# A change to a kernel

A Trainium2 kernel in Tile. Each change is traced through the code before it is run; then its result is given, and at the end why.

## The inputs

From the reference program:

~~~python
D_MODEL = 1024
BATCH = 1
SEQ = 256
DEPTH = 2
N_BRANCH = 4
W_BRANCH = 256
NORM_EPS = 1e-6
S5_GROUP = 16
S5_GROUPS = W_BRANCH // S5_GROUP
S5_STATE = 64
ATT_HEADS = 4
ATT_DIM = W_BRANCH // ATT_HEADS
IDX_HEADS = 4
IDX_DIM = 32
TOPK_MAX = 256
Q_BLOCK = 128
ROPE_THETA = 10000.0
RG_BLOCKS = 4
RG_BDIM = W_BRANCH // RG_BLOCKS
RG_C = 8.0
CONV_WIDTH = 4
RW_HEADS = 4
RW_DIM = W_BRANCH // RW_HEADS
RW_DECAY_LORA = 32
RW_A_LORA = 32
RW_GATE_LORA = 64
RW_GN_EPS = 64e-5
RW_WIDTHS = (W_BRANCH, W_BRANCH, W_BRANCH, RW_DECAY_LORA, RW_A_LORA, RW_GATE_LORA)
RW_COLS = 3 * W_BRANCH + RW_DECAY_LORA + RW_A_LORA + RW_GATE_LORA
IN_WIDTHS = (W_BRANCH,
             W_BRANCH, W_BRANCH, W_BRANCH,
             IDX_HEADS * IDX_DIM, IDX_DIM, IDX_HEADS,
             W_BRANCH, W_BRANCH,
             RW_COLS)
D_IN = 6 * W_BRANCH + IDX_HEADS * IDX_DIM + IDX_DIM + IDX_HEADS + RW_COLS
N_EXPERTS = 16
N_GROUPS = 4
EXP_PER_GROUP = N_EXPERTS // N_GROUPS
TOP_K = 2
~~~

## The kernel

This version passes the check below. Parts that the changes do not touch are left out, as marked.

~~~python
import math
from contextlib import ExitStack
import numpy as np
import concourse.bass as bass
import concourse.tile as tile
from concourse import mybir
from concourse.bass import ds
F32 = mybir.dt.float32
BF16 = mybir.dt.bfloat16
I32 = mybir.dt.int32
F32R = mybir.dt.float32r
AF = mybir.ActivationFunctionType
OP = mybir.AluOpType
AX = mybir.AxisListType
ET = mybir.EngineType
P = 128
L, D, T = 2, 1024, 256
W = 256
KT = D // P
NE, NPAIR, DE = 16, 8, 512
# ... lines 21 to 27 stand in the diff
PSB = dict(acc=3, mx=2, rw=3)
TM = (164, 256, 256, 256)
ROUND = 12582912.0
BIG, TINY = 1.0e30, 2.0 ** -126
MASKED = -3.0e38
TAKEN = -3.4e38
COLS = [("mix_g", 8), ("ffn_g", 8), ("gate_b", 32), ("lam_re", 8), ("lam_im", 8), ("log_step", 8),
# ... lines 35 to 50 left out
def emit(tc, I, out):
    with ExitStack() as ctx:
        _emit(ctx, tc, I, out)
def flat(ap):
    n = len(ap.shape)
    if n == 2:
        return ap
    names = " ".join("abcd"[: n - 1])
    return ap.rearrange(f"p {names} -> p ({names})")
def bc(ap, shape):
    return ap.to_broadcast(list(shape))
class Pages:
    def __init__(self, pool, name, n):
        self.tiles = [pool.tile([P, 2048], F32, tag=f"{name}{i}", name=f"{name}{i}") for i in range(n)]
        self.free_pages = list(range(n))
        self.slots = []
        self.used = {}
        self.owner = {}
    def page(self):
        i = self.free_pages.pop(0)
        return i
    def take(self, shape, dt=F32):
        n = 1
        for d in shape[1:]:
            n *= d
        k = (n + 511) // 512
        if k > 2:
            i = self.page()
            raw, own = self.tiles[i][:, 0:n], (i, None)
        else:
            got = None
            if k == 1:
                if not self.slots:
                    i = self.page()
                    self.used[i] = 0
                    self.slots += [(i, j) for j in range(4)]
                got = self.slots.pop(0)
            else:
                for q in self.slots:
                    if q[1] % 2 == 0 and (q[0], q[1] + 1) in self.slots:
                        got = q
                        self.slots.remove(q)
                        self.slots.remove((q[0], q[1] + 1))
                        break
                if got is None:
                    i = self.page()
                    self.used[i] = 0
                    self.slots += [(i, j) for j in range(2, 4)]
                    got = (i, 0)
            i, j = got
            self.used[i] += k
            raw, own = self.tiles[i][:, 512 * j:512 * j + n], (i, (j, k))
        if dt != F32:
            raw = raw.bitcast(dt)
            assert raw.shape[1] == n
        ap = raw
        if len(shape) > 2:
            names = "abcde"[: len(shape) - 1]
            ap = raw.rearrange(f"p ({' '.join(names)}) -> p {' '.join(names)}", **dict(zip(names, shape[1:])))
        self.owner[id(ap)] = (ap, own)
        return ap
    def free(self, *aps):
        for ap in aps:
            _, (i, s) = self.owner.pop(id(ap))
            if s is None:
# ... lines 116 to 119 left out
            self.used[i] -= k
            if not self.used[i]:
                self.slots = [q for q in self.slots if q[0] != i]
                self.free_pages.append(i)
def _emit(ctx, tc, I, out):
    nc = tc.nc
    V, S, G, PE = nc.vector, nc.scalar, nc.gpsimd, nc.tensor
    const = ctx.enter_context(tc.tile_pool(name="const", bufs=1))
    small = ctx.enter_context(tc.tile_pool(name="small", bufs=2))
    psp = ctx.enter_context(tc.tile_pool(name="psp", bufs=1, space=bass.MemoryType.PSUM))
    hH, hL = (const.tile([P, 2048], F32R, tag=n, name=n) for n in ("h_hi", "h_lo"))
    R = Pages(const, "ring", NR)
    M = Pages(const, "page", NM)
    uid = [0]
    def ct(name, shape, dt=F32):
        return const.tile(list(shape), dt, tag=name, name=name)
    def sm(tag, shape, dt=F32, bufs=2):
        uid[0] += 1
        return small.tile(list(shape), dt, tag=tag, name=f"{tag}_{uid[0]}", bufs=bufs)
    def wt(tag):
        uid[0] += 1
        return small.tile([P, 1024], F32R, tag=tag, name=f"{tag}_{uid[0]}", bufs=NW)
    def pt(tag, shape):
# ... lines 143 to 149 stand in the diff
        plan, k, ng, seen = [], 0, len(groups), [0] * 4
        for c in PLAN:
            if c.isdigit():
                plan += adas[k:k + ng] + [("gate", l, seen[int(c)], int(c))]
                k += ng
                seen[int(c)] += 1
            else:
                plan.append(("br", l, "abcd".index(c)))
        return plan
    for kt in range(KT):
        order.append((("ada", 0, 0, kt), I["ada_w"][0, 0, kt], 2048))
        if kt == XAT:
            order.append((("x",), I["x"].rearrange("(a p) d -> p a d", p=P), None))
    for l in range(L):
# ... lines 164 to 167 left out
        for b, n in enumerate(TM):
            order.append((("tm", l, b), I["w_tm"][l, b], KT * n))
        for b in range(3):
            order.append((("fm", l, b), I["w_fm"][l, b], 2048))
        for key in fill_plan(l):
            order.append((key, I[{"br": "branch"}.get(key[0], key[0]) + "_w"][key[1:]], 2048))
        for k2 in range(4):
            order.append((("out", l, k2), I["out_w"][l, k2], 2048))
        for pr in range(NPAIR + 1):
            if pr < NPAIR:
                order.extend((("w13", l, pr, kt), I["w13"][l, pr, kt], 2048) for kt in range(KT))
            if pr:
                order.extend((("w2", l, pr - 1, ft), I["w2"][l, pr - 1, ft], 2048) for ft in range(4))
    def issue():
        key, src, n = order[state["next"]]
        if n is None:
            state["next"] += 1
            t = M.take(list(src.shape))
            nc.sync.dma_start(t, src)
            loaded[key] = (t, M)
            return True
        pages = R if R.free_pages else M if state["wide"] and len(M.free_pages) > state["keep"] else None
        if pages is None:
            return False
        state["next"] += 1
        t = pages.take([P, 2048])
        nc.sync.dma_start(t[:, :n], src[:, :n])
        loaded[key] = (t, pages)
        return True
# ... lines 197 to 203 stand in the diff
    def get(key):
        if key not in loaded:
            ahead()
        return loaded[key][0]
    def done(*keys):
        for key in keys:
            t, pages = loaded.pop(key)
            pages.free(t)
        ahead()
# ... lines 213 to 218 stand in the diff
    for l in range(L):
        c = ct(f"cols{l}", [P, NCOL])
        nc.scalar.dma_start(c, I["cols"][l])
        cols.append(c)
    def col(l, name, i=0, n=1):
        o = COL[name][0] + i
        return cols[l][:, o:o + n]
    pos_i = ct("pos_i", [P, 2], I32)
    nc.scalar.dma_start(pos_i, I["pos"])
    freq = ct("freq", [P, 48])
    nc.scalar.dma_start(freq, row("freq", 48))
    rtb = ct("rtb", [P, NE])
    nc.scalar.dma_start(rtb, row("router_b", NE))
    rtw = ct("rtw", [P, KT, NE])
    nc.scalar.dma_start(rtw, I["router_w"])
    rel = M.take([P, P])
    G.iota(rel, pattern=[[1, P]], base=0, channel_multiplier=-1, allow_small_or_imprecise_dtypes=True)
    identr = ct("identr", [P, P], F32R)
    V.tensor_scalar(identr, rel, 0.0, None, op0=OP.is_equal)
    ident = identr.bitcast(F32)
    before = ct("before", [P, P], BF16)
    V.tensor_scalar(before, rel, 0.0, None, op0=OP.is_gt)
    M.free(rel)
    ones_b = ct("ones_b", [P, P], BF16)
    V.memset(ones_b, 1.0)
    blk1 = ct("blk1", [P, P])
# ... lines 245 to 247 left out
    slots, t = ct("slots", [P, 2 * P], BF16), M.take([P, 2 * P])
    G.iota(t, pattern=[[1, 2 * P]], base=0, channel_multiplier=0, allow_small_or_imprecise_dtypes=True)
# ... lines 250 to 252 left out
    G.iota(ti, pattern=[[1, 64]], base=0, channel_multiplier=0)
    for j in range(2):
        G.iota(si[64 * j:64 * j + 64], pattern=[[0, 64]], base=0, channel_multiplier=1)
    m2 = ct("m2", [P, 2, 64])
    V.tensor_tensor(m2[:, 0], ti, si, OP.is_gt)
    V.tensor_tensor(m2[:, 1], ti, si, OP.is_ge)
    eye = ct("eye", [P, 64])
    V.tensor_tensor(eye, ti, si, OP.is_equal)
    V.tensor_tensor(si, ti, si, OP.bitwise_xor)
    lev = ct("lev", [P, 6, 64], BF16)
    for k in range(6):
        V.tensor_scalar(ti, si, k, None, op0=OP.logical_shift_right)
        V.scalar_tensor_tensor(lev[:, k], ti, 1.0, m2[:, 0], op0=OP.is_equal, op1=OP.mult)
    M.free(si, ti)
    code16 = ct("code16", [P, NE])
    G.iota(code16, pattern=[[-1, NE]], base=NE, channel_multiplier=0, allow_small_or_imprecise_dtypes=True)
    ebase = ct("ebase", [P, NE])
    for e0, b_ in ((0, 32), (8, 96)):
        G.iota(ebase[:, e0:e0 + 8], pattern=[[P, 8]], base=b_, channel_multiplier=0, allow_small_or_imprecise_dtypes=True)
    tie = ct("tie", [P, 4, 4])
# ... lines 273 to 276 left out
    cw_c = ct("cw_c", [P, 1])
# ... lines 278 to 281 left out
        V.tensor_scalar(i, a.bitcast(I32), 1, None, op0=OP.logical_shift_right)
# ... lines 283 to 290 left out
    def rsqrt1(o, a, tag):
        i, t, h = sm(tag + "i", [P, 1], I32), sm(tag + "t", [P, 1]), sm(tag + "h", [P, 1])
        V.tensor_scalar(i, a.bitcast(I32), 1, None, op0=OP.logical_shift_right)
        V.tensor_scalar(h, a, -0.5, None, op0=OP.mult)
        V.tensor_scalar(i, i, -1.0, float(0x5F3759DF), op0=OP.mult, op1=OP.add)
        y = i.bitcast(F32)
        for k in range(3):
            V.tensor_scalar(t, y, y, h, op0=OP.mult, op1=OP.mult)
            nx = o if k == 2 else sm(tag + f"y{k}", [P, 1])
            V.scalar_tensor_tensor(nx, t, 1.5, y, op0=OP.add, op1=OP.mult)
            y = nx
    def mean_square(t, s0, s1, u):
        V.tensor_scalar(u, s0, 1.0 / D, 1e-6, op0=OP.mult, op1=OP.add)
        V.scalar_tensor_tensor(t, s1, 1.0 / D, u, op0=OP.mult, op1=OP.add)
# ... lines 305 to 332 left out
        V.tensor_scalar(q, q, 1.0, None, op0=OP.add)
# ... lines 334 to 369 left out
        V.tensor_scalar(p, p, 1.0, None, op0=OP.add)
        V.tensor_scalar(n, n, 127.0, 8388608.0, op0=OP.add, op1=OP.mult)
# ... lines 372 to 374 left out
    def log1p_twice(o, q, t, s):
        V.tensor_scalar(o, q, 2.0, None, op0=OP.add)
        V.reciprocal(o, o)
        V.tensor_tensor(o, o, q, OP.mult)
        V.tensor_tensor(t, o, o, OP.mult)
        V.tensor_scalar(s, t, 4.0 / 17, 4.0 / 15, op0=OP.mult, op1=OP.add)
        for c in (13, 11, 9, 7, 5, 3):
            V.tensor_tensor(s, s, t, OP.mult)
            V.tensor_scalar(s, s, 4.0 / c, None, op0=OP.add)
# ... lines 384 to 395 stand in the diff
    G.memset(ones_f, 1.0)
    def ada(l, g, kt):
        early = (l, g) in EARLY
        if kt == 0:
            b = M.take([P, 512])
            G.memset(b, 0.0)
            nc.scalar.dma_start(b[0:P:32, :], I["ada_b"][l, g])
            part[l, g] = b, pt("acc", [P, 512]) if early else M.take([P, 2048])
        b, p = part[l, g]
        w = get(("ada", l, g, kt))
        if early:
            for j in range(4):
                PE.matmul(p[32 * j:32 * j + 32, :], csil[:, kt, :], w[:, 512 * j:512 * j + 512],
                          start=kt == 0, stop=kt == KT - 1)
        else:
            for j in range(4):
                js = slice(512 * j, 512 * j + 512)
                if kt == 0:
                    S.activation(p[:, js], w[:, js], AF.Copy, scale=csil[:, kt, 0:1])
                else:
                    V.scalar_tensor_tensor(p[:, js], w[:, js], csil[:, kt, 0:1], p[:, js], op0=OP.mult, op1=OP.add)
        done(("ada", l, g, kt))
        if kt == KT - 1:
            if not early:
                a, p = p, pt("acc", [P, 512])
# ... lines 421 to 432 left out
    def ada_rows(o, r, j0):
        for j in range(2):
            p = pt("mx", [P, 512])
            q = slice(32 * (j0 + j), 32 * (j0 + j) + 1)
            PE.matmul(p, ones_f[q, :], r[q, :], start=True, stop=True)
            S.activation(o[:, 512 * j:512 * j + 512], p, AF.Copy, scale=0.5)
    def mod_values(l, g, r):
        o = ada_cols(r)
        if g < 2:
            sh = sm(f"shift{g}", [P, KT])
            V.tensor_copy(sh, flat(o[:, 2 * g:2 * g + 2, :]))
            mod[l, "shift", g] = sh
        if g != 1:
            sc = sm(f"scale{g}", [P, KT])
            j = 2 if g == 0 else 0
            V.scalar_tensor_tensor(sc, flat(o[:, j:j + 2, :]), 1.0, col(l, "mix_g" if g == 0 else "ffn_g", 0, 8),
                                   op0=OP.add, op1=OP.mult)
            mod[l, "scale", g // 2] = sc
# ... lines 451 to 454 left out
        if g == 2:
            rs, t = sm("rtws", [P, KT, NE], F32, 1), M.take([P, KT, NE])
            V.tensor_tensor(rs, rtw, bc(mod[l, "scale", 1][:, :, None], [P, KT, NE]), OP.mult)
            V.tensor_tensor(t, rtw, bc(mod[l, "shift", 1][:, :, None], [P, KT, NE]), OP.mult)
            p = pt("mx", [P, NE])
            for kt in range(KT):
                PE.matmul(p, ones_f, t[:, kt], start=kt == 0, stop=kt == KT - 1)
# ... lines 462 to 464 left out
            mod[l, "router"] = rs, rb
    def gate_rows(l, i):
        r = mod[l, "rows", i]
        o = M.take([P, 2, 512])
        ada_rows(flat(o), r, 2 * i)
        M.free(r)
        return flat(o), o
    def squares(ss, x, a, f):
        q = M.take([P, 512])
# ... lines 474 to 482 stand in the diff
    def norms(x):
        ss = square_sums()
        for a in range(2):
            for f in range(2):
                squares(ss, x, a, f)
        return [rstd(ss, a) for a in range(2)]
    def modT(x, rs, sc, sh, put):
        def one(kt, o, p):
            if kt % 2:
                S.activation(o, p, AF.Identity, scale=sc[:, kt:kt + 1], bias=sh[:, kt:kt + 1])
# ... lines 493 to 495 left out
        for a in range(2):
            S.activation(xh[a][0], x[:, a, 0:512], AF.Copy, scale=rs[a])
            V.tensor_scalar(xh[a][1], x[:, a, 512:D], rs[a], None, op0=OP.mult)
        for k2 in range(KT // 2):
# ... lines 500 to 507 left out
    def halves(hi, lo, a):
        S.activation(hi, a, AF.Copy)
        V.tensor_tensor(lo, a, hi.bitcast(F32), OP.subtract)
    def modT_halves(x, rs, sc, sh):
        def put(k2, p, one):
# ... lines 513 to 515 left out
            halves(hH[:, 512 * k2:512 * k2 + 512], hL[:, 512 * k2:512 * k2 + 512], flat(t))
            M.free(t)
        modT(x, rs, sc, sh, put)
    def hs(h, kt, a=None):
        return h[:, T * kt:T * kt + T] if a is None else h[:, T * kt + P * a:T * kt + P * a + P]
    def chunks(key, n):
        w = get(key)
        for c in range(2):
            hi, lo = wt("whi"), wt("wlo")
            halves(hi[:, :4 * n], lo[:, :4 * n], w[:, 4 * n * c:4 * n * c + 4 * n])
            if c:
                done(key)
            yield 4 * c, hi, lo
    def three(p, kt, wh, wl, first, last, a=None):
        for i, (w, h) in enumerate(((wh, hH), (wh, hL), (wl, hH))):
            x_ = hs(h, kt, a)
            f = dict(start=first and i == 0, stop=last and i == 2)
            if a is None:
# ... lines 534 to 536 left out
    def feat_steps(p, key, nb):
        n = nb * P
        for k0, hi, lo in chunks(key, n):
            for b in range(nb):
                for k in range(4):
                    q = slice(n * k + P * b, n * k + P * b + P)
                    three(p[:, b], k0 + k, hi[:, q], lo[:, q], b + k0 + k == 0, b + k0 + k == nb - 1 + KT - 1)
                    if k % 2:
                        yield
    def feat_mm(key, nb):
        p = pt("acc", [P, nb, T])
        for _ in feat_steps(p, key, nb):
            pass
        return p
    posf = ct("posf", [P, 2])
# ... lines 552 to 556 left out
    sins, coss = ct("sins", [P, 96 + NS]), ct("coss", [P, 96 + NS])
    rsin, rcos = (t[:, 0:96].rearrange("p (a f) -> p a f", a=2) for t in (sins, coss))
    sn5, cs5 = (t[:, 96:96 + NS].rearrange("p (l j) -> p l j", l=L) for t in (sins, coss))
    s5r = ct("s5r", [P, L, 8])
    s5c = ct("s5c", [P, L, 2, 8])
    rgsp = ct("rgsp", [P, L, 2])
    rghb = ct("rghb", [P, L, 4])
    hgb = ct("hgb", [P, L, 32])
    def prep():
        sh, s3 = [P, NS], [P, L, 8]
        lre, lim, a, b, sn, cs = (sm(f"s5p{k}", s3, F32, 1) for k in range(6))
        ne = NS + 2 * L
        ei, eo = sm("prei", [P, ne], F32, 1), sm("preo", [P, ne], F32, 1)
        lam = sm("prla", [P, 2 * L], F32, 1)
        for l in range(L):
            V.tensor_copy(ei[:, 8 * l:8 * l + 8], col(l, "log_step", 0, 8))
            V.tensor_copy(lam[:, 2 * l:2 * l + 2], col(l, "rg_lam", 0, 2))
            V.tensor_copy(lim[:, l], col(l, "lam_im", 0, 8))
            V.tensor_copy(lre[:, l], col(l, "lam_re", 0, 8))
        V.scalar_tensor_tensor(ei[:, NS:ne], lam, -1.0, lam, op0=OP.mult, op1=OP.min)
        exp_acc(eo, ei, [P, ne])
        st = eo[:, 0:NS].rearrange("p (l j) -> p l j", l=L)
        V.tensor_tensor(ang[:, 96:96 + NS], flat(lim), eo[:, 0:NS], OP.mult)
        V.tensor_tensor(a, lre, st, OP.mult)
        sincos(sins, coss, ang, [P, 96 + NS])
        M.free(ang)
        exp_acc(flat(s5r), flat(a), sh)
        V.tensor_tensor(cs, cs5, s5r, OP.mult)
        V.tensor_scalar(cs, cs, -1.0, None, op0=OP.add)
        V.tensor_tensor(sn, sn5, s5r, OP.mult)
        den, ls = st, ei[:, 0:NS].rearrange("p (l j) -> p l j", l=L)
        V.tensor_tensor(a, lre, lre, OP.mult)
        V.tensor_tensor(b, lim, lim, OP.mult)
        V.tensor_tensor(den, a, b, OP.add)
        V.reciprocal(den, den)
        V.tensor_tensor(a, cs, lre, OP.mult)
        V.tensor_tensor(b, sn, lim, OP.mult)
        V.tensor_tensor(a, a, b, OP.add)
        V.tensor_tensor(a, a, den, OP.mult)
        V.tensor_tensor(b, sn, lre, OP.mult)
        V.tensor_tensor(ls, cs, lim, OP.mult)
        V.tensor_tensor(b, b, ls, OP.subtract)
        V.tensor_tensor(b, b, den, OP.mult)
        for l in range(L):
            V.tensor_copy(s5c[:, l, 0], a[:, l])
            V.tensor_copy(s5c[:, l, 1], b[:, l])
        t1, t2 = sm("prt1", [P, 2 * L], F32, 1), sm("prt2", [P, 2 * L], F32, 1)
        log1p_twice(flat(rgsp), eo[:, NS:ne], t1, t2)
        V.tensor_scalar(lam, lam, -2.0, 0.0, op0=OP.mult, op1=OP.max)
        V.tensor_tensor(flat(rgsp), flat(rgsp), lam, OP.add)
        for l in range(L):
            V.tensor_scalar(rghb[:, l, 0:2], col(l, "rg_br", 0, 2), 0.5, None, op0=OP.mult)
            V.tensor_scalar(rghb[:, l, 2:4], col(l, "rg_bi", 0, 2), 0.5, None, op0=OP.mult)
            V.tensor_scalar(hgb[:, l], col(l, "gate_b", 0, 32), 0.5, None, op0=OP.mult)
    def s5_tables(l, tabs):
        cs, sn = M.take([P, 8, T]), M.take([P, 8, T])
        tt = M.take([P, 8, P])
        G.memset(cs[:, :, 0:1], 1.0)
        G.memset(sn[:, :, 0:1], 0.0)
        ec, es = cs5[:, l], sn5[:, l]
        n = 1
        while n < T:
            t1, sh = tt[:, :, 0:n], [P, 8, n]
            ecb, esb = bc(ec[:, :, None], sh), bc(es[:, :, None], sh)
            c0, s0, c1, s1 = cs[:, :, 0:n], sn[:, :, 0:n], cs[:, :, n:2 * n], sn[:, :, n:2 * n]
            G.tensor_tensor(t1, s0, esb, OP.mult)
            G.tensor_tensor(c1, c0, ecb, OP.mult)
            G.tensor_tensor(c1, c1, t1, OP.subtract)
            G.tensor_tensor(t1, c0, esb, OP.mult)
            G.tensor_tensor(s1, s0, ecb, OP.mult)
            G.tensor_tensor(s1, s1, t1, OP.add)
            if 2 * n < T:
                e2 = sm("s5e2", [P, 2, 8])
                t2 = sm("s5t2", [P, 8])
                G.tensor_tensor(t2, es, es, OP.mult)
                G.tensor_tensor(e2[:, 0], ec, ec, OP.mult)
                G.tensor_tensor(e2[:, 0], e2[:, 0], t2, OP.subtract)
                G.tensor_tensor(t2, ec, es, OP.mult)
                G.tensor_scalar(e2[:, 1], t2, 2.0, None, op0=OP.mult)
                ec, es = e2[:, 0], e2[:, 1]
            n *= 2
            yield
        M.free(tt)
        tabs += [cs, sn]
    B2, C8 = [P, 2, T], [P, 8, 64]
    def others(l, m, tabs, brs):
        dp = {}
        yield from dsa_in(l, dp)
        u, X, gt = M.take(B2), M.take(B2), M.take(B2)
        for b, o in enumerate((u, X, gt)):
            S.activation(o, feat_mm(("fm", l, b), 2), AF.Copy)
            yield
        state["fill"] = True
        yield from dsa(l, dp, brs)
        while not tabs:
            yield
        yield from s5(l, u, m, tabs, brs)
        yield from rglru(l, X, gt, m, brs)
    def idb(j):
        return ident[64 * j:64 * j + 64, 64 * j:64 * j + 64]
    def each(lhs, rhs):
        p = pt("rw", C8)
        for c in range(8):
            for j in range(2):
                q = slice(64 * j, 64 * j + 64)
                PE.matmul(p[q, c, :], lhs(q, c), rhs(q, c), start=True, stop=True)
        return p
    def rwkv(l, m, brs):
# ... lines 665 to 708 left out
        S.activation(d, d, AF.Tanh, scale=CW, bias=cw_c)
        V.tensor_scalar(d, d, 1.0, None, op0=OP.add)
# ... lines 711 to 720 left out
        S.activation(av, av, AF.Copy, scale=0.5, bias=0.5)
# ... lines 722 to 754 left out
        be = M.take(C8)
# ... lines 756 to 766 left out
        PE.matmul(flat(pbo), blk1, flat(bo), start=True, stop=True)
# ... lines 768 to 867 left out
        mean, var, rs = sm("rwmu", [P, 8]), sm("rwvar", [P, 8]), sm("rwrs", [P, 8])
# ... lines 869 to 887 left out
        brs[3] = o
# ... lines 889 to 1016 left out
        brs[1] = o
# ... lines 1018 to 1020 left out
        S.activation(q, q, AF.Copy, scale=0.044715, bias=1.0)
        V.tensor_tensor(q, q, y, OP.mult)
        S.activation(q, q, AF.Tanh, scale=math.sqrt(2.0 / math.pi))
        V.scalar_tensor_tensor(o, q, 1.0, y, op0=OP.add, op1=OP.mult)
        M.free(q)
    def s5(l, u, m, tabs, brs):
# ... lines 1027 to 1041 left out
        py = pt("mx", B2)
        for blk in range(2):
            ww = []
            for j in range(4 * blk, 4 * blk + 4):
                q = slice(32 * (j % 4), 32 * (j % 4) + 32)
# ... lines 1047 to 1051 left out
                z, z2, w = (M.take(B2) for _ in range(3))
                V.tensor_tensor(z, pbu, csb, OP.mult)
                V.tensor_tensor(z2, pbu, snb, OP.mult)
                G.tensor_tensor(z[:, 0], z[:, 0], z2[:, 1], OP.add)
                G.tensor_tensor(z[:, 1], z[:, 1], z2[:, 0], OP.subtract)
# ... lines 1057 to 1059 left out
                G.tensor_tensor(z2, w, snb, OP.mult)
# ... lines 1061 to 1087 left out
        for h in range(2):
            S.activation(o[:, h], pg[:, h], AF.Tanh, scale=0.25, bias=hb[:, h:h + 1])
        V.scalar_tensor_tensor(o, o, 1.0, g2, op0=OP.add, op1=OP.mult)
        V.tensor_scalar(o, o, 0.25, None, op0=OP.mult)
        M.free(g2, cs, sn)
        brs[0] = o
        yield
    def rglru(l, X, gt, m, brs):
        xc = M.take(B2)
        for h in range(2):
            S.activation(xc[:, h], X[:, h], AF.Identity, scale=col(l, "conv_w", 6 + h), bias=col(l, "conv_b", h))
# ... lines 1099 to 1104 left out
        for nm, o0 in (("rg_wr", 0), ("rg_wi", 2)):
            w = m(nm).rearrange("p (b c) -> p b c", b=2)
            p = pt("mx", B2)
            for b in range(2):
                for j in range(2):
                    q = slice(64 * j, 64 * j + 64)
                    PE.matmul(p[q, b, :], w[q, b, :], xc[q, b, :], start=True, stop=True)
            t = M.take(B2)
            for h in range(2):
                S.activation(t[:, h], p[:, h], AF.Tanh, scale=0.5, bias=rghb[:, l, o0 + h:o0 + h + 1])
# ... lines 1115 to 1117 left out
        for h in range(2):
            S.activation(tr[:, h], tr[:, h], AF.Tanh, scale=rgsp[:, l, h:h + 1], bias=rgsp[:, l, h:h + 1])
        Rr = M.take(B2)
        V.tensor_scalar(Rr, tr, 1.0, None, op0=OP.add)
# ... lines 1122 to 1124 left out
        V.scalar_tensor_tensor(xc, ti_, 1.0, xc, op0=OP.add, op1=OP.mult)
# ... lines 1126 to 1134 left out
        V.scalar_tensor_tensor(o, o, 0.5, g2, op0=OP.mult, op1=OP.mult)
        M.free(gt, g2)
        brs[2] = o
    s3 = [P, 2, NE]
    def fill(l, brs, mix):
        ts, gates, late = {}, 0, 1
        for key in fill_plan(l):
            if key[0] == "ada":
                ada(*key[1:])
                yield
            elif key[0] == "br":
                n = key[2]
                while brs[n] is None:
                    yield
                yield from merge(key, brs[n], ts, mix, gates == 16 and late)
                M.free(brs[n])
                late += gates == 16
            else:
                dp, n = key[2:]
                gates += 1
                while len(M.free_pages) < state["spare"] and not M.slots:
                    yield
                t = ts[n, dp] = M.take(B2)
                p = pt("acc", B2)
                yield from feat_steps(p, key, 2)
                for b in range(2):
                    i = 8 * n + 2 * dp + b
                    S.activation(t[:, b], p[:, b], AF.Tanh, scale=0.5, bias=hgb[:, l, i:i + 1])
    def merge(key, br, ts, mix, late):
        w = get(key).rearrange("p (k c) -> p k c", k=2)
        if late:
            bh, bl = (h[:, 2048 - 512 * late:2560 - 512 * late].rearrange("p (k t) -> p k t", k=2) for h in (hH, hL))
            halves(bh, bl, br)
        for dp in range(4):
            p = pt("acc", B2)
# ... lines 1170 to 1172 left out
            for b in range(2):
                for kt in range(2):
# ... lines 1175 to 1178 left out
                    else:
                        o = T * dp + P * b
                        PE.matmul(p[:, b], w[:, kt, o:o + P], br[:, kt], start=kt == 0, stop=kt == 1)
            if dp == (2 if late else 3):
                done(key)
            t = ts.pop((key[2], dp))
            V.scalar_tensor_tensor(t, t, 1.0, p, op0=OP.add, op1=OP.mult)
            if dp in mix:
                G.tensor_tensor(mix[dp], mix[dp], t, OP.add)
# ... lines 1188 to 1191 left out
    def mix_halves(mix, dp):
        q = slice(512 * dp, 512 * dp + 512)
        halves(hH[:, q], hL[:, q], flat(mix[dp]))
        M.free(mix[dp])
    def out_proj(l, x):
        keys = [("out", l, k2) for k2 in range(4)]
        gate1, g1 = gate_rows(l, 0)
        rs, rb = mod[l, "router"]
        lg = sm("molg", s3, F32, 1)
        banks, ss, plg = {}, sm("ss", [P, 2, 2]), [pt("rw", [P, NE]) for _ in range(2)]
# ... lines 1202 to 1206 left out
        def product(h, k2, tiles, wh, wl):
            for a in tiles:
                if k2 == 0:
                    banks[a, h] = pt("acc", [P, 512])
# ... lines 1211 to 1215 left out
        def add(a, h):
            xT = M.take([P, 4, P])
            hs = slice(512 * h, 512 * h + 512)
            t = M.take([P, 512])
            V.tensor_tensor(t, banks[a, h], gate1[:, hs], OP.mult)
            (V if a or h else G).tensor_tensor(x[:, a, hs], x[:, a, hs], t, OP.add)
            S.activation(t, x[:, a, hs], AF.Square, accum_out=ss[:, h, a:a + 1])
            M.free(t)
            p = pt("mx", [P, 4, P])
            for c in range(4):
                PE.transpose(p[:, c], x[:, a, 512 * h + P * c:512 * h + P * c + P], ident)
            V.tensor_copy(xT, p)
            for c in range(4):
                PE.matmul(plg[a], xT[:, c], rs[:, 4 * h + c], start=h + c == 0, stop=h + c == 4)
            M.free(xT)
# ... lines 1231 to 1237 stand in the diff
        def values(a, r):
            q = slice(D * a, D * a + D)
            S.activation(hH[:, q], x[:, a], AF.Copy, scale=r)
            V.scalar_tensor_tensor(hL[:, q], x[:, a], r, hH[:, q].bitcast(F32), op0=OP.mult, op1=OP.subtract)
        todo = [(h, k2) for h in range(2) for k2 in range(4)]
        after = {4: (0, 0), 5: (1, 0)}
        have = [halved(*todo[0])]
        for i, (h, k2) in enumerate(todo[:-2]):
            have.append(halved(*todo[i + 1]))
            product(h, k2, (0, 1), *have.pop(0))
# ... lines 1248 to 1267 left out
    def route(l, lg):
        sg, bi = sm("mosg", s3, F32, 1), sm("mobi", s3, F32, 1)
        V.tensor_scalar(sg, lg, 0.5, 0.5, op0=OP.mult, op1=OP.add)
# ... lines 1271 to 1276 left out
        V.tensor_reduce(flat(gs), pairs, AX.X, OP.max)
# ... lines 1278 to 1281 left out
        V.tensor_scalar(gh, flat(gr), 0.0, None, op0=OP.is_equal)
        oh = sm("mooh", [P, 2, 2, NE], F32, 1)
        ghb, g4 = bc(gh[:, :, None], [P, 8, 4]), [oh[:, i].rearrange("p a (g e) -> p (a g) e", e=4) for i in range(2)]
# ... lines 1285 to 1300 left out
        sid, wts = sm("mosid", [P, 2, 2]), sm("mow", [P, 2, 2])
        V.tensor_tensor(t4, oh, bc(sl[:, None], sh4), OP.mult)
        V.tensor_reduce(sid, t4, AX.X, OP.add)
        cnt, sel = sm("mocnt", [P, NE], F32, 1), sm("mosel", [P, 3, NPAIR], F32, 1)
        regi = sm("moregi", [P, NPAIR + 1], I32)
        V.tensor_copy(cnt, pk[:, 2])
        V.tensor_scalar(sel[:, 0], cnt[:, 8:16], 32.0, None, op0=OP.is_gt)
        V.tensor_scalar(regi[:, 0:NPAIR], sel[:, 0], 1024.0, None, op0=OP.mult)
# ... lines 1309 to 1311 left out
        V.tensor_reduce(sel[:, 0, 0:1], flat(sel[:, 1:3]), AX.X, OP.max)
        V.tensor_copy(regi[:, NPAIR:NPAIR + 1], sel[:, 0, 0:1])
        dn, u4 = sm("modn", [P, 2], F32, 1), M.take([P, 2, 2, NE])
        V.tensor_tensor(u4, oh, bc(sg[:, None], sh4), OP.mult)
        V.tensor_reduce(wts, u4, AX.X, OP.add)
        M.free(u4)
        V.tensor_tensor(dn, wts[:, 0], wts[:, 1], OP.add)
        V.reciprocal(dn, dn)
        V.tensor_tensor(wts, wts, bc(dn[:, None, :], [P, 2, 2]), OP.mult)
        used, ok = sm("mowu", [P, 2, 2]), sm("mook", [P, 1])
        V.tensor_scalar(ok, sel[:, 0, 0:1], -1.0, 1.0, op0=OP.mult, op1=OP.add)
        V.tensor_scalar(used, wts, ok, None, op0=OP.mult)
        return oh, sid, wts, used, regi
    def swiglu(h1, h3):
        a, b = M.take([P, 512]), M.take([P, 512])
        S.activation(a, h1, AF.Tanh, scale=0.5)
        V.scalar_tensor_tensor(b, a, 1.0, h1, op0=OP.add, op1=OP.mult)
        V.tensor_tensor(b, b, h3, OP.mult)
        M.free(a)
        return b
    def turn(b, tag="rw"):
        p = pt(tag, [P, 4, P])
        for c in range(4):
            PE.transpose(p[:, c, :], b[:, P * c:P * c + P], ident)
        gT = M.take([P, 4, P])
        S.activation(gT, p, AF.Copy)
        M.free(b)
        return gT
    def gather(l, pp, sid, wts, o):
        sc, sh = mod[l, "scale", 1], mod[l, "shift", 1]
        both = wt("whi")
        oh, ohT = (both[:, o:o + 512].rearrange("p (a s) -> p a s", a=2) for o in (0, 512))
        sp = sid
        if pp:
            sp = sm("mosp", [P, 2, 2])
            V.tensor_scalar(sp, sid, -256.0 * pp, None, op0=OP.add)
        for a in range(2):
            V.tensor_scalar(oh[:, a], slots, sp[:, 0, a:a + 1], None, op0=OP.is_equal)
            V.scalar_tensor_tensor(oh[:, a], slots, sp[:, 1, a:a + 1], oh[:, a].bitcast(F32), op0=OP.is_equal, op1=OP.add)
        xg = o["xg"] = M.take([P, KT, 2 * P])
        for kt in range(KT):
            p = pt("mx", [P, 2 * P])
            for i, (a, h) in enumerate(((0, hH), (0, hL), (1, hH), (1, hL))):
                PE.matmul(p, h[:, D * a + P * kt:D * a + P * kt + P], oh[:, a], start=i == 0, stop=i == 3)
            if kt % 2:
                S.activation(xg[:, kt], p, AF.Identity, scale=sc[:, kt:kt + 1], bias=sh[:, kt:kt + 1])
            else:
                V.tensor_scalar(xg[:, kt], p, sc[:, kt:kt + 1], sh[:, kt:kt + 1], op0=OP.mult, op1=OP.add)
            yield
        cw, t = M.take([P, 2, 2 * P]), M.take([P, 2, 2 * P])
# ... lines 1362 to 1368 stand in the diff
            for a in range(2):
                PE.matmul(p[:, i, P * a:P * a + P], oh[:, a, P * i:P * i + P], identr, start=True, stop=True)
        S.activation(ohT, p, AF.Copy)
        p = pt("rw", [P, 2])
        for i in range(2):
            for a in range(2):
                PE.matmul(p[:, i:i + 1], cw[:, a, P * i:P * i + P], ones_f[:, 0:1], start=a == 0, stop=a == 1)
        V.tensor_copy(w, p)
        M.free(t, cw)
    def combine(x, oh, yh, yl, ss=None):
        for a in range(2):
            for f in range(2):
                fs = slice(512 * f, 512 * f + 512)
                p = pt("acc", [P, 512])
                for y in (yh, yl):
                    PE.matmul(p, oh[:, P * a:P * a + P], y[:, fs], start=y is yh, stop=y is yl)
# ... lines 1385 to 1391 stand in the diff
            steps = None
            if i == 0:
                o = packs[pp] = {}
                steps = gather(l, pp, sid, used, o)
            rv = nc.values_load(regi[0:1, pr:pr + 1], engines=[ET.PE], min_val=0, max_val=1024,
                                skip_runtime_bounds_check_because="it is 1024 times a comparison's result")
            offs = regs[pr] = (rv, 0, 0, 1024)
            hh = [pt("rw" if i else "acc", [P, 512]) for _ in range(2)]
            for kt in range(KT):
                if steps:
                    next(steps)
                xg = packs[pp]["xg"]
                w = get(("w13", l, pr, kt))
                for f in range(2):
                    for g in range(4):
                        PE.matmul(hh[f][32 * g:32 * g + 32, :], xg[:, kt, P * i + 32 * g:P * i + 32 * g + 32],
                                  w[:, ds(offs[g] + 512 * f, 512)], start=kt == 0, stop=kt == KT - 1)
                done(("w13", l, pr, kt))
            if steps:
# ... lines 1411 to 1416 stand in the diff
            gT = turn(hidden.pop(pr), "acc" if i else "rw")
            yp = [pt("mx", [P, 512]) for _ in range(2)]
            for ft in range(4):
                w = get(("w2", l, pr, ft))
                for f in range(2):
                    for g in range(4):
                        PE.matmul(yp[f][32 * g:32 * g + 32, :], gT[:, ft, 32 * g:32 * g + 32],
# ... lines 1424 to 1429 stand in the diff
                V.scalar_tensor_tensor(t, yp[f], o["w"][:, i:i + 1], gate2[:, fs], op0=OP.mult, op1=OP.mult)
                halves(yh[:, fs], yl[:, fs], t)
                M.free(t)
# ... lines 1433 to 1451 stand in the diff
        def put(k2, p, one):
            for k in range(2):
                one(2 * k2 + k, hT[:, 2 * k2 + k], p[:, k])
        modT(x, rs, mod[l, "scale", 1], mod[l, "shift", 1], put)
        comb, t = sm("decb", s3, F32, 1), sm("det", s3, F32, 1)
        for a in range(2):
            V.tensor_scalar(comb[:, a], oh[:, 0, a], wts[:, 0, a:a + 1], None, op0=OP.mult)
            V.scalar_tensor_tensor(comb[:, a], oh[:, 1, a], wts[:, 1, a:a + 1], comb[:, a], op0=OP.mult, op1=OP.add)
        code = sm("deco", [P, 1], F32, 1)
        V.memset(code, float(NE))
        with tc.For_i(0, NPAIR, 1) as it:
            for s_ in range(2):
                cc, oe, wc = sm("decc", [P, 1], F32, 1), sm("deoe", [P, NE], F32, 1), sm("dewc", [P, 2], F32, 1)
                V.tensor_scalar(cc, code, -8.0 * s_, None, op0=OP.add)
                V.tensor_scalar(oe, code16, cc, None, op0=OP.is_equal)
                V.tensor_tensor(t, comb, bc(oe[:, None, :], s3), OP.mult)
                V.tensor_reduce(wc, t, AX.X, OP.add)
                for a in range(2):
                    hh = [pt("acc", [P, 512]) for _ in range(2)]
                    for kt in range(KT):
                        w = M.take([P, 1024])
                        nc.sync.dma_start(w, I["w13"][l, ds(it, 1), kt, :, 1024 * s_:1024 * s_ + 1024].rearrange("o p c -> (o p) c"))
                        for f in range(2):
# ... lines 1475 to 1481 stand in the diff
                        nc.sync.dma_start(w, I["w2"][l, ds(it, 1), ft, :, 1024 * s_:1024 * s_ + 1024].rearrange("o p c -> (o p) c"))
                        for f in range(2):
                            PE.matmul(yp[f], gT[:, ft], w[:, 512 * f:512 * f + 512], start=ft == 0, stop=ft == 3)
                        M.free(w)
                    M.free(gT)
                    for f in range(2):
                        y = M.take([P, 512])
                        fs = slice(512 * f, 512 * f + 512)
                        V.tensor_tensor(y, yp[f], gate2[:, fs], OP.mult)
                        V.scalar_tensor_tensor(x[:, a, fs], y, wc[:, a:a + 1], x[:, a, fs], op0=OP.mult, op1=OP.add)
                        M.free(y)
            V.tensor_scalar(code, code, -1.0, None, op0=OP.add)
# ... lines 1494 to 1511 stand in the diff
            steps += 1
# ... lines 1513 to 1521 stand in the diff
            pass
        done(("mats", l))
        for dp in range(4):
            mix_halves(mix, dp)
# ... lines 1526 to 1539 stand in the diff
    o = {}
    o["c"] = f("c").reshape(KT, P).T
    o["x"] = f("x").reshape(T, D)
    o["pos"] = f("positions").reshape(2, P).T
    o["ada_w"] = f("ada_w").reshape(L, KT, P, 3, 2048).transpose(0, 3, 1, 2, 4)
    o["ada_b"] = f("ada_b").reshape(L, 3, 4, 512)
    w = f("w_in")
    u, q, k, v, iq, ik, iw, rx, rg, rw = np.split(w, np.cumsum([256, 256, 256, 256, 128, 32, 4, 256, 256]), axis=-1)
    def feat(a, nb):
        n = a.shape[-1] // nb
        return a.reshape(L, KT, P, nb, n).transpose(0, 3, 2, 1, 4).reshape(L, nb, P, KT * n)
# ... lines 1551 to 1555 left out
    for b, a in enumerate((np.concatenate([iq, ik, iw], axis=-1), q, k, v)):
        tm[:, b, :, :KT * a.shape[-1]] = feat(a, 1)[:, 0]
    o["w_tm"] = tm
    o["w_fm"] = np.stack([feat(a, 1)[:, 0] for a in (u, rx, rg)], axis=1)
    gw = f("gate_w").reshape(L, KT, P, 4, 4, 256)
    o["gate_w"] = gw.transpose(0, 4, 3, 2, 1, 5).reshape(L, 4, 4, P, 2048)
    o["branch_w"] = f("branch_w").reshape(L, 4, 2, P, D).transpose(0, 1, 3, 2, 4).reshape(L, 4, P, 2048)
    o["out_w"] = f("out_w").reshape(L, 4, 2, P, D).transpose(0, 1, 3, 2, 4).reshape(L, 4, P, 2048)
    w1 = f("exp_w1").reshape(L, 2, NPAIR, KT, P, DE)
    w3 = f("exp_w3").reshape(L, 2, NPAIR, KT, P, DE)
    o["w13"] = np.stack([w1, w3], axis=0).transpose(1, 3, 4, 5, 2, 0, 6).reshape(L, NPAIR, KT, P, 2048)
    o["w2"] = f("exp_w2").reshape(L, 2, NPAIR, 4, P, D).transpose(0, 2, 3, 4, 1, 5).reshape(L, NPAIR, 4, P, 2048)
    o["router_w"] = f("router_w").reshape(KT, P, NE).transpose(1, 0, 2)
    o["router_b"] = f("router_b")
    o["final_g"] = f("final_norm_g")
# ... lines 1571 to 1610 left out
def kernel(**inputs):
# ... lines 1612 to 1615 left out
    I = {k[3:]: nc.dram_tensor(k, a.shape, mybir.dt.from_np(a.dtype), kind="ExternalInput").ap() for k, a in arrays.items()}
    out = nc.dram_tensor("out", (T, D), F32, kind="ExternalOutput").ap()
# ... lines 1618 to 1620 left out
    return r.results[0]["out"].reshape(1, T, D)
~~~

## The check

Each version is built for the chip and then run in the instruction-level simulator with its race detector on. The run must end, and the outputs must be finite and agree with the reference within bounds. A version can fail by a data race, a semaphore race, a deadlock, NaN or inf, wrong values, a read of memory that it has not written, or a refusal by the build. The simulator fills memory that was never written with NaN and refuses most reads of bytes that still belong to an earlier tile. Tile gives a tile its slot at its first write; tiles of one tag take their slots in the order in which the code first writes them, while other ready work may be reordered; a deadlock over slots is found when the kernel is built.

## Change 1, to the kernel above

~~~diff
--- before.py
+++ after.py
@@ -21,7 +21,7 @@
 EARLY = [(0, 0), (1, 0)]
 NW = 2
 NR, NM = 5, 15
-KEEP = 1
+KEEP, FREE0 = 1, 6
 FILL, SPARE = (2, 2, 2, 2, 1, 3, 3), 2
 XAT, MAT_AT = 3, 3
 PLAN = "1311330100b0322d22ac"
@@ -143,7 +143,7 @@
         uid[0] += 1
         return psp.tile(list(shape), F32, tag=tag, name=f"{tag}_{uid[0]}", bufs=PSB[tag])
     order, loaded = [], {}
-    state = dict(next=0, wide=False)
+    state = dict(next=0, wide=True, keep=FREE0)
     def fill_plan(l):
         groups = [(l, 1), (l, 2)] + ([(l + 1, 0)] if l + 1 < L else [])
         adas = [("ada", ll, g, kt) for ll, g in groups for kt in range(KT)]
@@ -197,7 +197,7 @@
     def ahead():
         while state["next"] < len(order):
             key = order[state["next"]][0]
-            if state["wide"] and key[0] not in ("br", "out", "w13", "w2", "gate", "ada"):
+            if state["wide"] and key[0] not in ("br", "out", "w13", "w2", "gate", "ada", "x"):
                 state["wide"] = False
             if not issue():
                 break
@@ -213,6 +213,12 @@
     cin = ct("cin", [P, KT])
     nc.scalar.dma_start(cin, I["c"])
     ahead()
+    csil = ct("csil", [P, KT, 32])
+    G.memset(csil, 0.0)
+    cth = ct("cth", [P, KT])
+    S.activation(cth, cin, AF.Tanh, scale=0.5)
+    V.scalar_tensor_tensor(cth, cth, 1.0, cin, op0=OP.add, op1=OP.mult)
+    lead = V.tensor_scalar(csil[:, :, 0], cth, 0.5, None, op0=OP.mult)
     def row(name, n):
         return bass.AP(tensor=I[name].tensor, offset=I[name].offset, ap=[[0, P], [1, n]])
     cols = []
@@ -384,12 +390,6 @@
         V.tensor_tensor(s, s, t, OP.mult)
         V.tensor_scalar(s, s, 4.0, None, op0=OP.add)
         V.tensor_tensor(o, s, o, OP.mult)
-    csil = ct("csil", [P, KT, 32])
-    G.memset(csil, 0.0)
-    cth = ct("cth", [P, KT])
-    S.activation(cth, cin, AF.Tanh, scale=0.5)
-    V.scalar_tensor_tensor(cth, cth, 1.0, cin, op0=OP.add, op1=OP.mult)
-    V.tensor_scalar(csil[:, :, 0], cth, 0.5, None, op0=OP.mult)
     mod = {}
     part = {}
     ones_f = ct("ones_f", [P, P])
@@ -474,9 +474,9 @@
         S.activation(q, x[:, a, 512 * f:512 * f + 512], AF.Square, accum_out=ss[a][:, f:f + 1])
         M.free(q)
     def rstd(ss, a):
-        t, r, u = sm(f"ss1{a}", [P, 1]), sm(f"rstd{a}", [P, 1]), sm(f"ss0{a}", [P, 1])
+        t, r, u = sm(f"ss1{a}", [P, 1]), sm(f"rstd{a}", [P, 1]), sm("ssu", [P, 1])
         mean_square(t, ss[a][:, 0:1], ss[a][:, 1:2], u)
-        rsqrt1(r, t, f"rs{a}")
+        rsqrt1(r, t, "rs1")
         return r
     def square_sums():
         return [sm(f"ss{a}", [P, 2]) for a in range(2)]
@@ -1231,7 +1231,7 @@
         def logits(a):
             u, t, r, q = sm("ssu", [P, 1]), sm("sst", [P, 1]), sm("rstd", [P, 1]), slice(D * a, D * a + D)
             mean_square(t, ss[:, 0, a:a + 1], ss[:, 1, a:a + 1], u)
-            rsqrt1(r, t, f"rs{a}")
+            rsqrt1(r, t, "rs1")
             V.scalar_tensor_tensor(lg[:, a], plg[a], r, rb, op0=OP.mult, op1=OP.add)
             S.activation(lg[:, a], lg[:, a], AF.Tanh, scale=0.5)
             return r
@@ -1362,7 +1362,7 @@
         for a in range(2):
             V.tensor_scalar(t[:, a], slots, sp[:, 0, a:a + 1], wts[:, 0, a:a + 1], op0=OP.is_equal, op1=OP.mult)
             V.tensor_scalar(cw[:, a], slots, sp[:, 1, a:a + 1], wts[:, 1, a:a + 1], op0=OP.is_equal, op1=OP.mult)
-        G.tensor_tensor(cw, cw, t, OP.add)
+        V.tensor_tensor(cw, cw, t, OP.add)
         p, w = pt("rw", [P, 2, 2 * P]), sm("moslw", [P, 2])
         o.update(oh=ohT, w=w)
         for i in range(2):
@@ -1385,7 +1385,8 @@
                 V.tensor_tensor(x[:, a, fs], x[:, a, fs], p, OP.add)
                 if ss:
                     squares(ss, x, a, f)
-    def experts(l, x, oh, sid, wts, used, regi, gate2):
+    scaled = {}
+    def experts(l, x, oh, sid, wts, used, regi, gate2, beside):
         packs, regs, hidden, outs = {}, {}, {}, {}
         def first(pr):
             i, pp = pr % 2, pr // 2
@@ -1411,6 +1412,11 @@
                 next(steps, None)
             else:
                 M.free(xg)
+            if pr == NPAIR - 1:
+                ov = nc.values_load(regi[0:1, NPAIR:NPAIR + 1], min_val=0, max_val=1,
+                                    skip_runtime_bounds_check_because="it is a comparison's result")
+                with tc.If(ov > 0):
+                    dense(l, x, oh, wts, gate2)
             hidden[pr] = swiglu(hh[0], hh[1])
         def second(pr):
             i, o, offs = pr % 2, packs[pr // 2], regs.pop(pr)
@@ -1424,6 +1430,8 @@
                                   w[:, ds(offs[g] + 512 * f, 512)], start=ft == 0, stop=ft == 3)
                 done(("w2", l, pr, ft))
             M.free(gT)
+            if pr == NPAIR - 1:
+                combine(x, *outs.pop(pr - 1))
             yh, yl = wt("wlo"), wt("wlo")
             for f in range(2):
                 fs, t = slice(512 * f, 512 * f + 512), M.take([P, 512])
@@ -1433,19 +1441,31 @@
             outs[pr] = o["oh"][:, i], yh, yl
         first(0)
         for pr in range(NPAIR):
+            if pr == NPAIR - 4:
+                state["keep"] = KEEP + 3
+            if pr == NPAIR - 3:
+                for _ in beside:
+                    pass
+                if l + 1 == L:
+                    fin = scaled["g"] = flat(M.take([P, 2, 512]))
+                    nc.scalar.dma_start(fin, row("final_g", D))
             if pr + 1 < NPAIR:
                 first(pr + 1)
-            if pr:
-                combine(x, *outs.pop(pr - 1))
-            if pr == NPAIR - 1:
-                ov = nc.values_load(regi[0:1, NPAIR:NPAIR + 1], min_val=0, max_val=1,
-                                    skip_runtime_bounds_check_because="it is a comparison's result")
-                with tc.If(ov > 0):
-                    dense(l, x, oh, wts, gate2)
+                if pr:
+                    combine(x, *outs.pop(pr - 1))
             second(pr)
         ss = square_sums()
         combine(x, *outs.pop(NPAIR - 1), ss)
-        return [rstd(ss, a) for a in range(2)]
+        if l + 1 < L:
+            return [rstd(ss, a) for a in range(2)]
+        rs = [None] * 2
+        for a, n in ((0, 2), (1, 1)):
+            for f in range(n):
+                fs = slice(512 * f, 512 * f + 512)
+                scaled[a, f] = M.take([P, 512])
+                V.tensor_tensor(scaled[a, f], x[:, a, fs], fin[:, fs], OP.mult)
+            rs[a] = rstd(ss, a)
+        return rs
     def dense(l, x, oh, wts, gate2):
         rs = norms(x)
         hT = M.take([P, KT, T])
@@ -1475,7 +1495,7 @@
                             PE.matmul(hh[f], hT[:, kt, P * a:P * a + P], w[:, 512 * f:512 * f + 512],
                                       start=kt == 0, stop=kt == KT - 1)
                         M.free(w)
-                    gT = turn(swiglu(hh[0], hh[1]))
+                    gT = turn(swiglu(hh[0], hh[1]), "acc")
                     yp = [pt("mx", [P, 512]) for _ in range(2)]
                     for ft in range(4):
                         w = M.take([P, 1024])
@@ -1494,18 +1514,23 @@
         M.free(hT)
     x = get(("x",))
     rs = norms(x)
+    tables = {l: [] for l in range(L)}
     for kt in range(KT):
         ada(0, 0, kt)
-    prep()
     for l in range(L):
         modT_halves(x, rs, mod[l, "scale", 0], mod[l, "shift", 0])
+        if l == 0:
+            prep()
         def m(name):
             o, n = MAT[name]
             return get(("mats", l))[:, o:o + n]
         brs, mix = [None] * 4, {}
         state["fill"], state["spare"] = False, SPARE
-        tabs = []
-        chains = [rwkv(l, m, brs), others(l, m, tabs, brs), s5_tables(l, tabs)]
+        mixers = ExitStack()
+        if l == 0:
+            mixers.enter_context(tc.issue_after(lead.ins))
+        tabs = tables[l]
+        chains = [rwkv(l, m, brs), others(l, m, tabs, brs)] + ([] if tabs else [s5_tables(l, tabs)])
         fl = fill(l, brs, mix)
         steps = 0
         while chains:
@@ -1513,9 +1538,10 @@
             for c in list(chains):
                 if next(c, chains) is chains:
                     chains.remove(c)
-                if state["fill"] and len(chains) < 3:
+                if state["fill"] and tabs:
                     for _ in range(FILL[min(steps // 8, 6)]):
                         next(fl, None)
+        mixers.close()
         state["spare"] = 0
         state["wide"], state["keep"] = True, KEEP
         for _ in fl:
@@ -1526,14 +1552,15 @@
         lg = out_proj(l, x)
         gate2, g2 = gate_rows(l, 1)
         oh, sid, wts, used, regi = route(l, lg)
-        rs = experts(l, x, oh, sid, wts, used, regi, gate2)
+        rs = experts(l, x, oh, sid, wts, used, regi, gate2, s5_tables(l + 1, tables[l + 1]) if l + 1 < L else ())
         M.free(g2)
-    fin = flat(M.take([P, 2, 512]))
-    nc.scalar.dma_start(fin, row("final_g", D))
     for a in range(2):
         for f in range(2):
             fs = slice(512 * f, 512 * f + 512)
-            V.scalar_tensor_tensor(x[:, a, fs], x[:, a, fs], rs[a], fin[:, fs], op0=OP.mult, op1=OP.mult)
+            if a and f:
+                V.scalar_tensor_tensor(x[:, a, fs], x[:, a, fs], rs[a], scaled["g"][:, fs], op0=OP.mult, op1=OP.mult)
+            else:
+                S.activation(x[:, a, fs], scaled[a, f], AF.Copy, scale=rs[a])
             nc.sync.dma_start(out[P * a:P * a + P, fs], x[:, a, fs])
 def layout(i):
     f = lambda n: np.asarray(i[n])
~~~

### Trace

1. Inventory.
- `FREE0 = 6`, `wide=True, keep=FREE0`: early prefetch into M pages. `"x"` joins the wide list.
- `csil`, `cth` and their ops move up, and the last op is kept as `lead`.
- `rstd` takes tag `"ssu"` for `u`; `rsqrt1` takes `"rs1"` in both callers.
- `G.tensor_tensor(cw, cw, t...)` becomes V.
- `experts` gains `beside`. Dense moves into `first(7)`, `combine(6)` into `second(7)`. New `scaled` products appear, and `turn` in dense uses `"acc"`.
- `prep` moves after the first `modT_halves`. `tables` spans layers, `issue_after(lead.ins)` wraps layer 0's mixers, and the fill condition becomes `tabs`.
- The final scaling uses `scaled`.

2. Early prefetch. Does `state["keep"]` exist when read? The dictionary now holds it, and `ahead()` runs after both Pages exist. The order is ada 0..3, x, ada 4..7. R's 5 pages take ada 0..4. x takes an M page (15 to 14), ada 5..7 take three more (14 to 11), each passing `> 6`. The next keys belong to layer 0; the first printed one is `"tm"`, not in the list, so `wide` becomes False and such weights use only R. The lines before it are left out. No page shortage is visible.

3. `csil` move. Readers are `ada`'s matmuls and scale operands, all later. Writers: `G.memset(csil, 0.0)`, then V into column 0, a tracked write after write. `cin` comes from `nc.scalar.dma_start(cin, I["c"])` just above. `V`, `S`, `G` and `ct` are defined earlier. `ones_f` keeps its memset in the old place. Every byte is written before its first read.

4. Tags. `u` used `ss0{a}`; now `"ssu"`, a [P,1] tag that `logits` already names. `rsqrt1` now shares `rs1i`, `rs1t`, `rs1h`, `rs1y0`, `rs1y1`. Could two buffers deadlock? In one call `i`, `t`, `h` and the `y` tiles die within the call, and the result goes to `o`, a different tag. Call three's first write waits on call one's last reader, which depends on nothing from call three. `rstd0`/`rstd1` results have two slots: initial, dense, end of layer. The initial ones are read in `modT_halves`, long before the third instance. No cycle.

5. V addition in `gather`: `cw` and `t` are fp32 [P,2,256] SBUF pages, both starting at partition 0, so it is no case of inputs in different quadrants. Legal.

6. Experts loop by hand. pr=0: first(1), no combine, second(0). pr=1: first(2), combine(0), second(1). pr=4: keep becomes 4, first(5), combine(3), second(4). pr=5: `beside`, first(6), combine(4), second(5). pr=6: first(7) with dense, combine(5), second(6). pr=7: no first; second(7) turns and multiplies, then `combine(x, *outs.pop(6))`, then `wt("wlo")` twice. Afterwards combine(7). Each pair is popped once. `wlo` has NW=2 slots: `yh, yl` of pair 6 are read by combine(6), written in code before pair 7's tiles first write, so the slots are released without a cycle. `whi` is unaffected.

7. PSUM at combine(6) in second(7): `yp` holds both `mx`; `gT` came from `"acc"` and is already copied to SBUF; combine takes one `acc` at a time of 3. Free.

8. Dense inside first(7). i=1, so `hh` holds two `rw` tiles, unread until `swiglu` after the If. Can dense run out of PSUM inside the block? Its `hh` takes 2 `acc`, `turn(..., "acc")` takes the third, `yp` takes 2 `mx`. On the next `a`, `hh` waits for swiglu's reads, which are inside the block. The third `rw` is untouched by the printed lines. The bank tag inside modT is left out; one tile at a time would fit any tag. No outer `acc` tile lives across the If, since combine(5) follows it. It closes on the count 2+1=3.

9. Values with dense earlier. Is `norms(x)` still over the right x? In overflow `ok` is 0, so `used` is 0 and every pair's `o["w"]` is 0: the combines add zero before or after. Without overflow the block is skipped. Order is immaterial. `regi` is computed in `route`, before this.

10. Pages in dense and `beside`. At pr=4 keep=4, so `ahead` leaves at least four free M pages as weights are consumed; first(5) also frees pack 2's `xg`. At pr=5 layer 0 takes `cs` and `sn` (2048 each, 2 pages) and `tt` (1024, at most one page): 4 to 1, then back to at least 1, likely 2, after `M.free(tt)`. first(6) takes `xg` (one page), then each `done` can return a page before `cw` and `t` are taken, after eight yields. Could `page()` pop an empty list? While free is at or below 4, `ahead` takes no M page for weights, so consumed M weights raise the count. In dense, `hT` takes one page, the temporaries about two, with fixed holdings of x, gate2, cs, sn and a slot page out of 15. It appears to fit; the exact slot total cannot be formed, as `ada_cols` and modT are partly left out.

11. Tables across layers. `s5_tables(1, ...)` reads `cs5[:, 1]`, `sn5[:, 1]`, written by `prep` for both layers in one `sincos`. `tabs = tables[l]` is nonempty at layer 1, so no third chain is made, and `while not tabs` does not spin. In layer 0 the list fills as `tt` is freed, so `state["fill"] and tabs` opens when the generator ends. s5 frees `cs, sn` once. Pool writes to recycled pages follow tracked readers of the same page tiles.

12. `prep` after `modT_halves`. Does modT read a table? It reads `rs`, `mod` and x. `hgb` is read in `fill`, and `rghb`, `rgsp`, `s5c` in chains, later. `M.free(ang)` moves with it, so at most one page stays longer, with 11 free before other takes. Closed.

13. `issue_after(lead.ins)`: NoSync edges from layer 0's Vector instructions to an early Vector instruction. `lead` depends only on `cin`, `cth` and the memset, none a mixer product, so no cycle. `mixers.close()` ends it; for layer 1 the ExitStack is empty.

14. Ending. At layer 1 `fin` is loaded at pr=5, and `scaled["g"]` is never freed. `scaled[0,0]`, `scaled[0,1]`, `scaled[1,0]` multiply x after the last combine. The final loop takes ACT Copy with `scale=rs[a]` for those three and the three-operand V form for (1,1). All four blocks give x·r·g. A [P,1] scale pointer is a form that the Trainium skill's ScalarE page allows. The squares read x before the overwrite, tracked.

15. Weighing. No printed line gives a fault. The riskiest access is dense's PSUM use with pair 7's `hh` still open, closed by `turn(swiglu(hh[0], hh[1]), "acc")` and the 3-bank count; next come the pages for `beside`, covered by `state["keep"] = KEEP + 3`. The forecast is that this version passes, with a small risk of running out of pages or slots at build.

Verdict before the run: it passes the check (chance of passing: 83 in 100).

### Result

The version passed the check.

## Why change 1 passed

A near version deadlocked:

~~~text
DeadlockException: Deadlock detected!
Tile rw_583_5480 (needed by I-5347, BassTileConditionalBlock from kernel.py::1418) is waiting for a slot of tag 'rw' of pool 'psp' (bufs=3); only 2 of that tag's slots are held (by rw_551_5269, rw_552_5270), but this control-flow block can't start until as many are free as its body uses.
If the tiles on a line above must be live at the same time, raise bufs= for their tag or give some of them another tag.
  line 1645, in kernel: with tile.TileContext(nc) as tc:
~~~

From that version to this one:

~~~diff
--- before.py
+++ after.py
@@ -1496,5 +1496,5 @@
                                       start=kt == 0, stop=kt == KT - 1)
                         M.free(w)
-                    gT = turn(swiglu(hh[0], hh[1]))
+                    gT = turn(swiglu(hh[0], hh[1]), "acc")
                     yp = [pt("mx", [P, 512]) for _ in range(2)]
                     for ft in range(4):
~~~

The weak place is the overflow block moved into `first(7)`. There `hh` is `pt("rw" if i else "acc", [P, 512])` with i = 1, so two of the three `rw` slots (`PSB` has `rw=3`) hold pair 7's products, and `hidden[pr] = swiglu(hh[0], hh[1])`, which reads them, stands after `with tc.If(ov > 0):`. One slot is left.

The near version differs only in `gT = turn(swiglu(hh[0], hh[1]))`, whose default tag is `rw`. Its message says that the block needs `rw_583_5480`, that two slots are held by `rw_551_5269` and `rw_552_5270`, likely pair 7's `hh`, and that the block cannot start until as many are free as its body uses. The deciding rule is the message's: a block needs its body's slots free before it starts. The body traces four `turn` calls, two `s_` by two `a`; one free slot did not suffice. The exact number required is not printed.

With `"acc"` those calls use a tag no outer tile holds across the block: pair 6's `hh` was already read by its `swiglu`, and `combine(5)` comes later. Inside, two `hh` plus one `turn` tile fit `acc=3`. The kernel before the change called `turn` with `rw` too; it was protected because the block followed `first(pr + 1)`, so pair 7's `swiglu` preceded it in the code.

On a chip. No chip run of this version is shown, and a pass in the simulator leaves that open.

The trace in hindsight. The forecast was right. Step 8 decided it: it noted that `hh` is unread until after the If, counted two plus one `acc` tiles, and named the `"acc"` argument. One clause there is false: "one tile at a time would fit any tag". The near version's `turn` tiles are each copied out at once, one slot of `rw` was free, and the block still could not start, because its slots must be free beforehand. Step 10 rested on left-out lines for its page total, step 2 on the unprinted keys after the first weights; the pass settles both for this build, as it does the `issue_after` ordering of step 13. An overflow input's path through the block is not shown to have run.

To carry over. When a conditional block is moved before the readers of live PSUM tiles, count for each tag its body uses the slots held outside across the block: the block needs its slots free before it starts, and one free slot may not serve a body that takes the tag several times in turn.
